# A change to a kernel

A Trainium2 kernel in Tile for eight cores. Each change is traced through the code before it is run; then its result is given, and at the end why.

## The inputs

From the reference program:

~~~python
D_MODEL = 2048
BATCH = 1
SEQ = 256
DEPTH = 1
MIX_WIDTH = D_MODEL
POOL_WIDTH = D_MODEL // 2
POOL_WINDOWS = (2, 4, 8, 16)
N_POOL_GROUPS = len(POOL_WINDOWS)
POOL_GROUP_DIM = POOL_WIDTH // N_POOL_GROUPS
HGRN_WIDTH = MIX_WIDTH - POOL_WIDTH
HGRN_EXPAND = 128
HGRN_HEADS = HGRN_WIDTH // HGRN_EXPAND
HGRN_HEAD_I = HGRN_WIDTH // HGRN_HEADS
HGRN_QK = HGRN_HEADS * HGRN_EXPAND
IN_WIDTH = POOL_WIDTH + 2 * HGRN_QK + 2 * HGRN_WIDTH
CHUNK = 64
D_FF = 5632
N_MOD = 9
EPS = 1e-6
kernel_name = "hybrid_pool_hgrn2_macaron_adaln"
_drawn_inputs = setup_float32
def setup_float32(seed: int = 0) -> dict:
    key = jax.random.key(0)
    ks = jax.random.split(key, 20)
    L, D = DEPTH, D_MODEL
    nrm = jax.random.normal
    return {
        "x": nrm(ks[0], (BATCH, SEQ, D), jnp.float32),
        "c": nrm(ks[1], (BATCH, D), jnp.float32),
        "w_ada": nrm(ks[2], (L, D, N_MOD * D), jnp.float32) * (0.5 * D ** -0.5),
        "b_ada": nrm(ks[3], (L, N_MOD * D), jnp.float32) * 0.01,
        "norm1_w": 1.0 + 0.02 * nrm(ks[4], (L, D), jnp.float32),
        "ffn1_gate": nrm(ks[5], (L, D, D_FF), jnp.float32) * D ** -0.5,
        "ffn1_up": nrm(ks[6], (L, D, D_FF), jnp.float32) * D ** -0.5,
        "ffn1_down": nrm(ks[7], (L, D_FF, D), jnp.float32) * D_FF ** -0.5,
        "norm2_w": 1.0 + 0.02 * nrm(ks[8], (L, D), jnp.float32),
        "w_in": nrm(ks[9], (L, D, IN_WIDTH), jnp.float32) * D ** -0.5,
        "pool_w": nrm(ks[10], (L, N_POOL_GROUPS, POOL_GROUP_DIM, POOL_GROUP_DIM), jnp.float32) * POOL_GROUP_DIM ** -0.5,
        "pool_scale": 1.0 + 0.1 * nrm(ks[11], (L, POOL_WIDTH), jnp.float32),
        "lb_logits": 0.1 * nrm(ks[12], (L + 1, HGRN_QK), jnp.float32),
        "gnorm_w": 1.0 + 0.02 * nrm(ks[13], (L, HGRN_HEAD_I), jnp.float32),
        "w_out": nrm(ks[14], (L, MIX_WIDTH, D), jnp.float32) * MIX_WIDTH ** -0.5,
        "norm3_w": 1.0 + 0.02 * nrm(ks[15], (L, D), jnp.float32),
        "ffn2_gate": nrm(ks[16], (L, D, D_FF), jnp.float32) * D ** -0.5,
        "ffn2_up": nrm(ks[17], (L, D, D_FF), jnp.float32) * D ** -0.5,
        "ffn2_down": nrm(ks[18], (L, D_FF, D), jnp.float32) * D_FF ** -0.5,
        "final_norm_w": 1.0 + 0.02 * nrm(ks[19], (D,), jnp.float32),
    }
def setup_float32(seed=0):
    import zlib
    import numpy as np
    out = dict(_drawn_inputs(seed))
    spreads = {}
    factors = {'b_ada': 5.355,
     'norm1_w': 8.0,
     'norm2_w': 8.0,
     'pool_scale': 9.099,
     'lb_logits': 8.0,
     'gnorm_w': 27.175,
     'norm3_w': 31.44,
     'final_norm_w': 25.599}
    for name, (base, spread) in spreads.items():
        noise = np.random.default_rng([zlib.crc32(name.encode()), seed]).standard_normal(out[name].shape)
        drawn = base * np.exp(spread * noise) if base else spread * noise
        out[name] = __import__('jax').numpy.asarray(drawn.astype(out[name].dtype))
    for name, factor in factors.items():
        out[name] = (out[name] * factor).astype(out[name].dtype)
    return out
def setup_inputs():
    return {k: jnp.asarray(v).astype(jnp.bfloat16) for k, v in setup_float32(0).items()}
~~~

## The kernel

This version passes the check below. Parts that the changes do not touch are left out, as marked.

~~~python
from contextlib import ExitStack
import numpy as np
import ml_dtypes
import concourse.bass as bass
import concourse.tile as tile
from concourse import mybir
BF = mybir.dt.bfloat16
F32 = mybir.dt.float32
AF = mybir.ActivationFunctionType
OP = mybir.AluOpType
AX = mybir.AxisListType
G = [list(range(8))]
D = 2048
EPS = 1e-6
WINDOWS = (2, 4, 8, 16)
LO_LEVELS = (16, 8, 4, 2, 1)
MESH = ("core_a", "core_b", "hbm")
def input_shard_spec():
    return {
        "ffn1_gate": (None, None, MESH),
        "ffn1_up": (None, None, MESH),
        "ffn1_down": (None, MESH, None),
        "ffn2_gate": (None, None, MESH),
        "ffn2_up": (None, None, MESH),
        "ffn2_down": (None, MESH, None),
    }
def _pool_table():
    t = np.arange(256)
    out = np.zeros((4, 256, 256), np.float32)
    for g, w in enumerate(WINDOWS):
        s = t[:, None]
        m = (s <= t[None, :]) & (s > t[None, :] - w)
        out[g] = m / np.minimum(t + 1, w)[None, :]
        out[g] -= np.eye(256)
    return out.astype(ml_dtypes.bfloat16)
def _mask_table():
    p = np.arange(128) % 32
    t = np.arange(32)
    m = np.zeros((128, 6, 32), np.float32)
    for l, b in enumerate(LO_LEVELS):
        same = (p[:, None] // (2 * b)) == (t[None, :] // (2 * b))
        m[:, l] = same & ((p[:, None] % (2 * b)) < b) & ((t[None, :] % (2 * b)) >= b)
    m[:, 5] = p[:, None] == t[None, :]
    return m.astype(ml_dtypes.bfloat16), (np.arange(128)[:, None] // 32 == np.arange(128)[None, :] // 32).astype(ml_dtypes.bfloat16)
def _decay_table():
    cols = []
# ... lines 47 to 55 left out
    for t in range(128):
        v = np.zeros(128, np.float32)
        v[t + 1:] = 1
        cols.append(v)
    for t in range(128):
        v = np.zeros(128, np.float32)
        v[:t + 1] = 1
        cols.append(v)
    return np.stack(cols, 1).astype(ml_dtypes.bfloat16)
def kernel(tc, ins, outs):
    nc = tc.nc
    pid = nc.partition_id()
    t_ident = nc.inline_tensor(np.eye(128, dtype=ml_dtypes.bfloat16), name="c_ident")
    t_pool = nc.inline_tensor(_pool_table(), name="c_pool")
    masks = _mask_table()
    t_mask = nc.inline_tensor(masks[0], name="c_mask")
    t_bmask = nc.inline_tensor(masks[1], name="c_bmask")
    t_decay = nc.inline_tensor(_decay_table(), name="c_decay")
    issued = []
    def load(out, in_, cost):
        d = nc.sync.dma_start(out=out, in_=in_)
        total = cost
        for prev, pc in reversed(issued):
            if total >= 3.3:
                tc.add_manual_dep(
# ... lines 81 to 87 left out
    with tc.sbuf_pool(name="one", bufs=1) as one, tc.sbuf_pool(name="rot", bufs=2) as rot, \
# ... lines 89 to 91 left out
        def S(shape, dt, name):
            return one.tile(shape, dt, name=name)
# ... lines 94 to 97 left out
        def L(shape, dt, name):
            return cur[0].tile(shape, dt, name=name)
        def next_stage(name):
            stage.close()
            cur[0] = stage.enter_context(tc.sbuf_pool(name=name, bufs=1, reuse_waits="tile"))
        ident = S([128, 128], BF, "ident")
# ... lines 104 to 110 left out
        for T in range(2):
# ... lines 112 to 118 left out
        bmask = S([128, 128], BF, "bmask")
        ptab = S([128, 2, 256], BF, "ptab")
        decay = S([128, 1152], BF, "decay")
        xo = L([128, 2, 256], BF, "xo")
        def late_smalls():
            sy = nc.sync.dma_start
            sy(out=xo[:], in_=x_in[:, bass.ds(pid * 256, 256)].rearrange("(a p) d -> p a d", p=128))
            sy(out=smb[0:2, :], in_=own(ins["norm2_w"][0]))
            sy(out=smb[2:4, :], in_=own(ins["norm3_w"][0]))
            sy(out=smb[4:6, :], in_=own(ins["final_norm_w"]))
            sy(out=smb[6:7, :], in_=ins["gnorm_w"][:, :])
            sy(out=smb[7:9, :], in_=ins["lb_logits"][:, bass.ds(pid * 128, 128)])
            sy(out=smb[9:11, :], in_=ins["pool_scale"][0, bass.ds((pid // 2) * 256, 256)].rearrange("(a b) -> a b", b=128))
            sy(out=mask[:], in_=t_mask[:, :, :])
            sy(out=bmask[:], in_=t_bmask[:, :])
            sy(out=ptab[:], in_=t_pool[bass.ds(pid // 2, 1), :, :].rearrange("o (a p) t -> p (o a) t", p=128))
            sy(out=decay[:], in_=t_decay[:, :])
        idle = S([128, 512], BF, "idle")
        nc.gpsimd.memset(idle[:], 0.0)
        def keep_clock(n):
            ps = pmm.tile([128, 512], F32, name="mm")
            for _ in range(n):
                nc.tensor.matmul(ps[:], lhsT=idle[:, 0:128], rhs=idle[:], start=True, stop=True)
        ones = S([128, 128], BF, "ones")
        nc.vector.memset(ones[:], 1.0)
# ... lines 144 to 149 left out
        wd = S([128, 6, D], BF, "wd")
        nc.gpsimd.memset(wd[0:64, 5, :], 0.0)
        xT = S([128, 2, 256], F32, "xT")
        send = [S([128, 8, 256], BF, f"send{T}") for T in range(2)]
        rb = [S([128, 8, 256], BF, f"rb{T}") for T in range(2)]
        ub = [S([128, 8, 260], BF, f"ub{T}") for T in range(2)]
        ub2 = [S([128, 8, 260], BF, f"ub2{T}") for T in range(2)]
        um = [S([128, 260], BF, f"um{T}") for T in range(2)]
        for T in range(2):
            nc.vector.memset(um[T][:], 0.0)
        mrecv = S([128, 8, 4], F32, "mrecv")
        ssrecv = [S([128, 8, 1], F32, f"ssrecv{i}") for i in range(4)]
        mod = S([128, 9, 2], F32, "mod")
        table = nc.scalar.preload_act_table_set
        table("natural_log_exp_and_others")
        cols = S([128, 47], F32, "cols")
        cact = S([128, 16], BF, "cact")
        w_ada = ins["w_ada"][0]
        def ada_load(j):
            w = adap.tile([128, 16, 256], BF, name="wada")
            src = w_ada[:, bass.ds(pid * 256 + j * D, 256)].rearrange("(k p) f -> p k f", p=128)
            for h in range(2):
                load(w[:, 8 * h:8 * h + 8, :], src[:, 8 * h:8 * h + 8, :], 1.6)
            return w
        def ada_mm(j, w):
            ps = pmm.tile([128, 512], F32, name="mm")
            for c in range(2):
                for k in range(16):
                    nc.tensor.matmul(ps[:, c:c + 1], lhsT=w[:, k, 128 * c:128 * c + 128], rhs=cact[:, k:k + 1],
                                     start=k == 0, stop=k == 15)
            for c in range(2):
                b = 16 + 9 * c + j
                nc.vector.tensor_add(out=mod[:, j, c:c + 1], in0=ps[:, c:c + 1], in1=cols[:, b:b + 1])
        wa = [ada_load(1), ada_load(0)]
        pst = pmm.tile([128, 1024], BF, name="mm")
# ... lines 185 to 193 left out
        pst = pmm.tile([128, 1024], BF, name="mm")
        nc.tensor.transpose(pst[:, 0:20], sma[:], ident[0:20, 0:20])
        nc.vector.tensor_copy(out=cols[:, 16:36], in_=pst[:, 0:20])
        def rstd(out, ms, scale):
            nc.scalar.activation(out=out, in_=ms, func=AF.Ln, scale=scale, bias=epsc[:])
            return nc.scalar.activation(out=out, in_=out, func=AF.Exp, scale=-0.5)
        ss0 = L([128, 2], F32, "ss0")
        xnT = L([128, 16, 256], BF, "xnT")
        for T in range(2):
# ... lines 203 to 207 left out
            for q in range(2):
                ps = pgu.tile([128, 8, 128], BF, name="gu")
                for k in range(8):
                    kt = 8 * q + k
                    nc.tensor.transpose(ps[:, k, :], xt[:, T, 128 * kt:128 * kt + 128], ident[:])
                eng = nc.scalar.copy if T + q == 2 else nc.vector.tensor_copy
                eng(out=xnT[:, 8 * q:8 * q + 8, 128 * T:128 * T + 128], in_=ps[:])
        def load_gu(w, gname, uname):
            for e in range(8):
                ks = slice(2 * e, 2 * e + 2)
                for gi, nm in enumerate((gname, uname)):
                    src = ins[nm][0].rearrange("(k p) f -> p k f", p=128)
                    load(w[:, ks, 704 * gi:704 * gi + 704], src[:, ks, :], 1.1)
        def load_down(nm):
            src = ins[nm][0]
            for k in (4, 3, 2, 1, 0):
                load(wd[:, k, :], src[64 + 128 * k:192 + 128 * k, :], 1.6)
            load(wd[64:128, 5, :], src[0:64, :], 0.8)
        def coll(n, shared):
            return tc.collective(replica_groups=G, shared_outs=[s[:] for s in shared], sems=n)
        def gather(cc, i, out, in_, pat="R p f -> S p R f"):
            inc = cc.remote_dma_broadcast_einops(out, in_, remote_sem=cc.sems[i], repeat=pat)
            cc.wait_inc(cc.sems[i], inc, acquire=[out])
        def a2a(cc, i, T):
            inc = cc.remote_dma_broadcast_einops(rb[T][:], send[T][:], remote_sem=cc.sems[i], rearrange="R p S f -> S p R f")
            cc.wait_inc(cc.sems[i], inc, acquire=[rb[T][:]])
        wo = S([128, 3, D], BF, "wo")
        pw = S([128, 256], BF, "pw")
        def tok(T):
            return slice(128 * T, 128 * T + 128)
        def act_in(buf, T, kt, n=128):
            o = 130 * (kt % 2)
            return buf[T][:, kt // 2, o:o + n]
        def reduce_half(T, gate):
            t1 = rot.tile([128, 4, 256], BF, name="t1")
            nc.vector.tensor_add(out=t1[:], in0=rb[T][:, 0:4, :], in1=rb[T][:, 4:8, :])
            yield
            t2 = rot.tile([128, 2, 256], BF, name="t2")
            nc.vector.tensor_add(out=t2[:], in0=t1[:, 0:2, :], in1=t1[:, 2:4, :])
            yield
            t3 = rot.tile([128, 2, 128], F32, name="t3")
            nc.vector.tensor_add(out=t3[:].rearrange("p c t -> p (c t)"), in0=t2[:, 0, :], in1=t2[:, 1, :])
            yield
            for c in range(2):
                nc.vector.scalar_tensor_tensor(out=xT[:, c, tok(T)], in0=t3[:, c, :], scalar=gate[:, c:c + 1],
                                               in1=xT[:, c, tok(T)], op0=OP.mult, op1=OP.add)
        def next_input(cc, i, T, amul, buf):
            for c in range(2):
                nc.vector.tensor_scalar_mul(out=um[T][:, 130 * c:130 * c + 128], in0=xT[:, c, tok(T)], scalar1=amul[:, c:c + 1])
            gather(cc, i, buf[T][:], um[T][:])
        def squares(T):
            sq = rot.tile([128, 2, 128], BF, name="sq")
            nc.scalar.activation(out=sq[:], in_=xT[:, :, tok(T)], func=AF.Square)
            return sq
        def sumsq(sq):
            pss = pmm.tile([128, 512], F32, name="mm")
            for c in range(2):
                nc.tensor.matmul(pss[:, 0:1], lhsT=sq[:, c, :], rhs=ones[:, 0:1], start=c == 0, stop=c == 1)
            return pss
        def next_ss(cc, i, sq, recv):
            pss = sumsq(sq)
            so = rot.tile([128, 1], F32, name="so")
            nc.scalar.copy(out=so[:], in_=pss[:, 0:1])
            gather(cc, i, recv[:], so[:])
        def tok_rstd(src, out):
            nc.vector.tensor_reduce(out=out, in_=src, axis=AX.X, op=OP.add)
            return rstd(out, out, 1.0 / D)
        def bcast_rows(rc, name):
            ps = pmm.tile([128, 512], F32, name="mm")
            dg = rot.tile([128, 128], F32, name="dg")
            nc.vector.tensor_scalar_mul(out=dg[:], in0=identf[:], scalar1=rc)
            nc.tensor.matmul(ps[:, 0:128], lhsT=onesf[:], rhs=dg[:], start=True, stop=True)
            o = S([128, 128], F32, name)
            nc.scalar.copy(out=o[:], in_=ps[:, 0:128])
            return o
        def run(gen, n=99):
            for _ in range(n):
                if next(gen, gen) is gen:
                    return
        half_g = S([128, 2, 2], F32, "half_g")
        amul = S([128, 3, 2], F32, "amul")
        def down(T, engs):
            for q in range(4):
                ps = pgu.tile([128, 2, 2, 128], F32, name="gu")
                n = 0
                for r in range(2):
                    for c in range(2):
                        kt = 2 * (2 * q + r) + c
                        for k in (4, 3, 2, 1, 0, 5):
                            nc.tensor.matmul(ps[:, r, c, :], lhsT=wd[:, k, 128 * kt:128 * kt + 128], rhs=act[:, k, tok(T)],
                                             start=n == 0, stop=n == 23, skip_group_check=True)
                            n += 1
                eng = nc.vector.tensor_copy if engs[q] == "v" else nc.scalar.copy
                eng(out=send[T][:, 2 * q:2 * q + 2, :], in_=ps[:].rearrange("p r c t -> p r (c t)"))
                yield
        shift_cols = um[0][:].rearrange("p (c t) -> p c t", c=2)[:, :, 128]
        with coll(7, [mrecv] + rb + ub + ssrecv[0:2]) as cc:
            ada_mm(0, wa[1])
            keep_clock(5)
            msend = S([128, 4], F32, "msend")
            nc.vector.scalar_tensor_tensor(out=msend[:, 0:2], in0=mod[:, 1, :], scalar=1.0, in1=cols[:, 34:36],
                                           op0=OP.add, op1=OP.mult)
            nc.vector.tensor_copy(out=msend[:, 2:4], in_=mod[:, 0, :])
            gather(cc, 0, mrecv[:], msend[:])
# ... lines 312 to 321 left out
            def silu(**kw):
                nc.scalar.activation(func=AF.Silu, **kw)
            def evac1(i, ps):
                if i == 5:
                    silu(out=sg1[64:128, 4, :], in_=ps[0:64, 0, :])
                    held.append(ps)
                    return
                lo = i - 1 if i else 5
                silu(out=sg1[0:64, i, :], in_=ps[64:128, 0, :])
                silu(out=sg1[64:128, lo, :], in_=ps[0:64, 0, :])
                nc.vector.tensor_mul(out=act[:, i, :], in0=ps[:, 1, :], in1=sg1[:, i, :])
                if i == 0:
                    nc.vector.tensor_mul(out=act[64:128, 5, :], in0=held[0][64:128, 0, :], in1=sg1[64:128, 5, :])
            tiles = [pgu.tile([128, 2, 256], F32, name="gu") for _ in range(6)]
            def mm1(i, kt, st, sp):
                if i < 5:
                    for h in range(2):
                        nc.tensor.matmul(tiles[i][:, h, :], lhsT=gu1[:, kt, 768 * h + 128 * i:768 * h + 128 * i + 128],
                                         rhs=xnT[:, kt, :], start=st and h == 0, stop=sp and h == 1, skip_group_check=True)
                else:
                    nc.tensor.matmul(tiles[i][:, 0, :], lhsT=gu1[:, kt, 640:768], rhs=xnT[:, kt, :],
                                     start=st, stop=sp, skip_group_check=True)
# ... lines 344 to 346 left out
            for n, i in enumerate((5, 4, 3, 2, 1, 0)):
# ... lines 348 to 350 left out
                if n == 2:
                    pst2 = pmm.tile([128, 1024], BF, name="mm")
                    nc.tensor.transpose(pst2[:, 0:11], smb[:], ident[0:11, 0:11])
                    nc.vector.tensor_copy(out=cols[:, 36:47], in_=pst2[:, 0:11])
                    pso = pmm.tile([128, 2, 256], BF, name="mm")
# ... lines 356 to 381 left out
            nc.vector.tensor_scalar_mul(out=half_g[:, 0, :], in0=mod[:, 2, :], scalar1=0.5)
            dn = down(1, "vsss")
            run(dn, 1)
            ada_mm(4, wa[1])
            nc.vector.scalar_tensor_tensor(out=amul[:, 1, :], in0=mod[:, 4, :], scalar=1.0, in1=cols[:, 36:38],
                                           op0=OP.add, op1=OP.mult)
            ada_mm(3, wa[2])
            nc.vector.tensor_copy(out=shift_cols, in_=mod[:, 3, :])
            run(dn, 1)
            run(reduce_half(0, half_g[:, 0, :]))
            next_input(cc, 3, 0, amul[:, 1, :], ub)
            sq = squares(0)
            run(dn, 1)
            next_ss(cc, 4, sq, ssrecv[0])
            run(dn)
            a2a(cc, 2, 1)
            keep_clock(4)
            next_stage("mixer")
            AT = [L([128, 128], BF, f"AT{T}") for T in range(2)]
# ... lines 401 to 403 left out
            def z_mm(T, *slots):
                n = 129 - T
                if T not in za:
                    za[T] = pgu.tile([128, 512], F32, name="gu")
                    zb[T] = pgu.tile([128, 512], F32, name="gu")
# ... lines 409 to 424 left out
            def bias_cols(ps, i):
                nc.vector.tensor_copy(out=bia[:, i:i + 2], in_=ps[:, 0:260].rearrange("p (c t) -> p c t", c=2)[:, :, 128])
                nc.vector.tensor_scalar_mul(out=nbi[:, i:i + 2], in0=bia[:, i:i + 2], scalar1=-1.0)
            def two(ap):
                return ap.rearrange("p (c t) -> p c t", c=2)
            def wide(T, ps, name):
                z = L([128, 2, 128], F32, f"{name}{T}")
                nc.vector.tensor_mul(out=z[:], in0=two(ps[:, 0:260])[:, :, 0:128],
                                     in1=rb2[T][:].unsqueeze(1).broadcast_to([128, 2, 128]))
                return z
            yq, yk, gg, zpt, vt, kkq, E = {}, {}, {}, {}, {}, {}, {}
            yp, yh, eg, vbs = {}, {}, {}, {}
            def chain(T):
# ... lines 438 to 452 left out
                plf = pmm.tile([128, 1024], BF, name="mm")
# ... lines 454 to 464 left out
                for h in range(2):
                    dps = pgu.tile([128, 512], F32, name="gu")
# ... lines 467 to 481 left out
                pd = pgu.tile([128, 512], F32, name="gu")
# ... lines 483 to 513 left out
                po_ = pgu.tile([128, 512], F32, name="gu")
# ... lines 515 to 523 left out
                psn = pmm.tile([128, 512], F32, name="mm")
# ... lines 525 to 531 left out
            def others(T):
                z = wide(T, zb[T], "zgv")
                e = eg[T] = L([128, 128], F32, f"eg{T}")
                nc.scalar.activation(out=e[:], in_=z[:, 0, :], func=AF.Exp, scale=-1.0, bias=nbi[:, 2:3])
                nc.scalar.activation(out=e[:], in_=e[:], func=AF.Ln, bias=1.0)
                nc.scalar.activation(out=e[:], in_=e[:], func=AF.Exp, scale=-1.0)
                vb = vbs[T] = L([128, 128], BF, f"vb{T}")
                nc.vector.tensor_scalar_add(out=vb[:], in0=z[:, 1, :], scalar1=bia[:, 3:4])
                yield
                pv = pmm.tile([128, 1024], BF, name="mm")
                nc.tensor.transpose(pv[:, 0:128], vb[:], ident[:])
                gg[T] = L([128, 128], BF, f"gg{T}")
                nc.vector.scalar_tensor_tensor(out=gg[T][:], in0=z[:, 0, :], scalar=bia[:, 2:3], in1=e[:], op0=OP.add, op1=OP.mult)
                vt[T] = L([128, 128], BF, f"vt{T}")
                nc.vector.tensor_copy(out=vt[T][:], in_=pv[:, 0:128])
            def pool(T):
                zpt[T] = L([128, 128], BF, f"zpt{T}")
                nc.scalar.mul(out=zpt[T][:], in_=zb[T][:, 260:388], mul=rc2[:, T:T + 1])
                yield
                pp = pmm.tile([128, 512], F32, name="mm")
                for s in range(T + 1):
                    nc.tensor.matmul(pp[:, 0:128], lhsT=zpt[s][:], rhs=ptab[:, s, tok(T)], start=s == 0, stop=s == T)
                pl = vbs[T]
                nc.scalar.copy(out=pl[:], in_=pp[:, 0:128])
                yield
                py = pmm.tile([128, 2, 128], F32, name="mm")
                for h in range(2):
                    nc.tensor.matmul(py[:, h, :], lhsT=pw[:, 128 * h:128 * h + 128], rhs=pl[:], start=h == 0, stop=h == 1,
                                     skip_group_check=True)
                yp[T] = L([128, 2, 128], BF, f"yp{T}")
                for h in range(2):
                    nc.scalar.mul(out=yp[T][:, h, :], in_=py[:, h, :], mul=cols[:, 45 + h:46 + h])
            wops = {}
            def w_out_mm(T, part, engs=""):
                for q in range(4):
                    if part == 0:
                        wops[T, q] = pgu.tile([128, 2, 2, 128], F32, name="gu")
                    ps = wops[T, q]
                    for k, y in ((0, yp[T][:, 0, :]), (1, yp[T][:, 1, :])) if part == 0 else ((2, yh[T][:]),):
                        for r in range(2):
                            for c in range(2):
                                kt = 2 * (2 * q + r) + c
                                nc.tensor.matmul(ps[:, r, c, :], lhsT=wo[:, k, 128 * kt:128 * kt + 128], rhs=y,
                                                 start=k == 0 and r + c == 0, stop=k == 2 and r + c == 2, skip_group_check=True)
                    if part == 1:
                        eng = nc.vector.tensor_copy if engs[q] == "v" else nc.scalar.copy
                        eng(out=send[T][:, 2 * q:2 * q + 2, :], in_=ps[:].rearrange("p r c t -> p r (c t)"))
            def row_scale(T):
                tok_rstd(ssrecv[T][:].rearrange("p r o -> p o r"), rc2[:, T:T + 1])
                rb2[T] = bcast_rows(rc2[:, T:T + 1], f"rb2{T}")
# ... lines 582 to 595 left out
            sq = squares(1)
            next_ss(cc, 6, sq, ssrecv[1])
            run(cA, 1)
            bias_cols(zb[0], 2)
            oA = others(0)
            run(oA, 1)
        with coll(6, rb + ub2 + ssrecv[2:4]) as cc:
            wa = [ada_load(5), ada_load(7), ada_load(6)]
            load_gu(gu2, "ffn2_gate", "ffn2_up")
            run(cA, 1)
            run(oA)
            run(cA, 1)
# ... lines 608 to 631 left out
            run(oB)
            run(cB, 1)
            z_mm(1, 4)
            run(cB, 1)
            pB = pool(1)
            run(pB, 1)
            ada_mm(5, wa[0])
            run(cB, 1)
            run(pB, 1)
            ada_mm(7, wa[1])
            nc.vector.scalar_tensor_tensor(out=amul[:, 2, :], in0=mod[:, 7, :], scalar=1.0, in1=cols[:, 38:40],
                                           op0=OP.add, op1=OP.mult)
            ada_mm(6, wa[2])
            nc.vector.tensor_copy(out=shift_cols, in_=mod[:, 6, :])
            run(reduce_half(0, mod[:, 5, :]))
            run(cB)
            run(pB)
            next_input(cc, 2, 0, amul[:, 2, :], ub2)
            sq = squares(0)
            w_out_mm(1, 0)
            next_ss(cc, 3, sq, ssrecv[2])
            w_out_mm(1, 1, "ssss")
            a2a(cc, 1, 1)
            keep_clock(6)
            G_, U_ = (lambda i: 128 * i), (lambda i: 768 + 128 * i)
            MIX = 640
            banksA = [[G_(3), U_(3), MIX], [G_(2), U_(2), U_(4)], [G_(1), U_(1), G_(4)], [G_(0), U_(0)]]
            banksB = [[MIX, G_(4), U_(4)], [G_(3), U_(3), G_(2), U_(2)], [G_(1), U_(1), G_(0), U_(0)]]
            pa = [pgu.tile([128, 512], F32, name="gu") for _ in banksA]
            pb = []
            def gu_mm(T, kt, bs):
                w, n = (130, 129) if T == 0 else (128, 128)
                for b in bs:
                    units = (banksA, banksB)[T][b]
                    for j, o in enumerate(units):
                        nc.tensor.matmul((pa, pb)[T][b][:, w * j:w * j + n], lhsT=gu2[:, kt, o:o + 128],
                                         rhs=act_in(ub2, T, kt, n), start=kt == 0 and j == 0,
                                         stop=kt == 15 and j == len(units) - 1, skip_group_check=True)
            for kt in range(11):
                gu_mm(0, kt, range(4))
            rc3 = S([128, 2], F32, "rc3")
            rb3 = {}
            def row_scale3(T):
                tok_rstd(ssrecv[2 + T][:].rearrange("p r o -> p o r"), rc3[:, T:T + 1])
                rb3[T] = bcast_rows(rc3[:, T:T + 1], f"rb3{T}")
            row_scale3(0)
            run(reduce_half(1, mod[:, 5, :]))
            next_input(cc, 4, 1, amul[:, 2, :], ub2)
            next_ss(cc, 5, squares(1), ssrecv[3])
            for kt in range(11, 16):
                gu_mm(0, kt, range(4))
        next_stage("ffn2")
        load_down("ffn2_down")
        wa8 = ada_load(8)
        b3 = L([128, 11], F32, "b3")
        sg2 = L([128, 6, 256], BF, "sg")
        gmix = L([128, 256], F32, "gmix")
        def evac_mix(T, ps):
            nc.vector.tensor_mul(out=gmix[:, tok(T)], in0=ps, in1=rb3[T][:])
            silu(out=sg2[64:128, 4, tok(T)], in_=gmix[0:64, tok(T)], bias=b3[0:64, 10:11])
        def evac2(i, T, pair):
            lo = i - 1 if i else 5
            gf = rot.tile([128, 2, 128], F32, name="gf")
            if isinstance(pair, tuple):
                for h in range(2):
                    nc.vector.tensor_mul(out=gf[:, h, :], in0=pair[h], in1=rb3[T][:])
            else:
                nc.vector.tensor_mul(out=gf[:], in0=pair, in1=rb3[T][:].unsqueeze(1).broadcast_to([128, 2, 128]))
            bg = b3[:, 2 * i:2 * i + 1]
            silu(out=sg2[0:64, i, tok(T)], in_=gf[64:128, 0, :], bias=bg[64:128, :])
            silu(out=sg2[64:128, lo, tok(T)], in_=gf[0:64, 0, :], bias=bg[0:64, :])
            yield
            nc.vector.scalar_tensor_tensor(out=act[:, i, tok(T)], in0=gf[:, 1, :], scalar=b3[:, 2 * i + 1:2 * i + 2],
                                           in1=sg2[:, i, tok(T)], op0=OP.add, op1=OP.mult)
            if i == 0:
                nc.vector.scalar_tensor_tensor(out=act[64:128, 5, tok(T)], in0=gmix[64:128, tok(T)], scalar=b3[64:128, 10:11],
                                               in1=sg2[64:128, 5, tok(T)], op0=OP.add, op1=OP.mult)
        def evac_all(T, gens):
            prev = None
            for g in gens:
                run(g, 1)
                if prev is not None:
                    run(prev)
                prev = g
            run(prev)
        row_scale3(1)
        table("silu_and_others")
        blk = lambda b, n: pa[b][:, 130 * n:130 * n + 128]
        bcol = lambda b, n: pa[b][:, 0:130 * n].rearrange("p (n t) -> p n t", t=130)[:, :, 128]
        nc.vector.tensor_copy(out=b3[:, 10:11], in_=pa[0][:, 388:389])
        nc.vector.tensor_copy(out=b3[:, 9:10], in_=pa[1][:, 388:389])
        nc.vector.tensor_copy(out=b3[:, 8:9], in_=pa[2][:, 388:389])
        evac_mix(0, blk(0, 2))
        nc.vector.tensor_copy(out=b3[:, 6:8], in_=bcol(0, 2))
        nc.vector.tensor_copy(out=b3[:, 4:6], in_=bcol(1, 2))
        nc.vector.tensor_copy(out=b3[:, 2:4], in_=bcol(2, 2))
        nc.vector.tensor_copy(out=b3[:, 0:2], in_=bcol(3, 2))
        evac_all(0, [evac2(4, 0, (blk(2, 2), blk(1, 2)))] +
                 [evac2(i, 0, two(pa[3 - i][:, 0:260])[:, :, 0:128]) for i in (3, 2, 1, 0)])
        for b in range(3):
            pb.append(pgu.tile([128, 512], F32, name="gu"))
            for kt in range(16):
                gu_mm(1, kt, (b,))
        dnA = down(0, "ssss")
        gens = []
        for b in range(3):
            q4 = pb[b][:].rearrange("p (n t) -> p n t", n=4)
            if b == 0:
                evac_mix(1, q4[:, 0, :])
                gens.append(evac2(4, 1, q4[:, 1:3, :]))
            else:
                i = 5 - 2 * b
                gens.append(evac2(i, 1, q4[:, 0:2, :]))
                gens.append(evac2(i - 1, 1, q4[:, 2:4, :]))
        evac_all(1, gens)
        table("natural_log_exp_and_others")
        rc4 = S([128, 3], F32, "rc4")
        of = L([128, 3, 8, 256], BF, "of")
        def quarter(t, i):
            return t[:].rearrange("p r t -> p (r t)")[:, 1024 * i:1024 * i + 1024].rearrange("p (r t) -> p r t", r=8)
        ranges = ((0, 128, send[0][:], rb[0][:], ub[0], um[0]),
                  (128, 64, quarter(send[1], 0), quarter(rb[1], 0), ub[1], um[1]),
                  (192, 64, quarter(send[1], 1), quarter(rb[1], 1), ub2[0], um[0]))
        def down64(i, engs):
            t0, n, snd = ranges[i][0:3]
            for q in range(2):
                ps = pgu.tile([128, 4, 2, 64], F32, name="gu")
                for m in range(8):
                    kt = 8 * q + m
                    for k in (4, 3, 2, 1, 0, 5):
                        nc.tensor.matmul(ps[:, m // 2, m % 2, :], lhsT=wd[:, k, 128 * kt:128 * kt + 128], rhs=act[:, k, t0:t0 + n],
                                         start=m == 0 and k == 4, stop=m == 7 and k == 5, skip_group_check=True)
                eng = nc.vector.tensor_copy if engs[q] == "v" else nc.scalar.copy
                eng(out=snd[:, 4 * q:4 * q + 4, :], in_=ps[:].rearrange("p r c t -> p r (c t)"))
                yield
        with coll(6, rb + ub + [ub2[0]]) as cc:
            def exchange(i):
                snd, rcv = ranges[i][2:4]
                inc = cc.remote_dma_broadcast_einops(rcv, snd, remote_sem=cc.sems[i], rearrange="R p S f -> S p R f")
                cc.wait_inc(cc.sems[i], inc, acquire=[rcv])
            def finish(i):
                t0, n, _, rcv, dst, msg = ranges[i]
                t1 = rot.tile([128, 4, 256], BF, name="t1")[:, :, 0:2 * n]
                nc.vector.tensor_add(out=t1, in0=rcv[:, 0:4, :], in1=rcv[:, 4:8, :])
                t2 = rot.tile([128, 2, 256], BF, name="t2")[:, :, 0:2 * n]
                nc.vector.tensor_add(out=t2, in0=t1[:, 0:2, :], in1=t1[:, 2:4, :])
                t3 = rot.tile([128, 2, 128], F32, name="t3")[:, :, 0:n]
                nc.vector.tensor_add(out=t3, in0=t2[:, 0, :].rearrange("p (c t) -> p c t", c=2),
                                     in1=t2[:, 1, :].rearrange("p (c t) -> p c t", c=2))
                us = []
                for c in range(2):
                    x = xT[:, c, t0:t0 + n]
                    nc.vector.scalar_tensor_tensor(out=x, in0=t3[:, c, :], scalar=half_g[:, 1, c:c + 1], in1=x,
                                                   op0=OP.mult, op1=OP.add)
                    u = rot.tile([128, 128], BF, name="u")[:, 0:n]
                    nc.vector.tensor_scalar_mul(out=u, in0=x, scalar1=cols[:, 40 + c:41 + c])
                    us.append(u)
                sq = rot.tile([128, 2, 128], BF, name="sq")[:, :, 0:n]
                nc.scalar.activation(out=sq, in_=xT[:, :, t0:t0 + n], func=AF.Square)
                yield
                pt = pgu.tile([128, 256], BF, name="gu")
                for c in range(2):
                    nc.tensor.transpose(pt[0:n, 128 * c:128 * c + 128], us[c], ident[:])
                nc.vector.tensor_copy(out=msg[0:n, 0:256], in_=pt[0:n, :])
                pss = pmm.tile([128, 512], F32, name="mm")
                for c in range(2):
                    nc.tensor.matmul(pss[0:n, 0:1], lhsT=sq[:, c, :], rhs=ones[:, 0:1], start=c == 0, stop=c == 1)
                nc.scalar.copy(out=msg[0:n, 256:258].bitcast(F32), in_=pss[0:n, 0:1])
                gather(cc, 3 + i, dst[0:n].bitcast(F32), msg[0:n, :].bitcast(F32))
            def store(i):
                t0, n, _, _, dst, _ = ranges[i]
                ssg = S([128, 8], F32, f"ssg{i}")
                nc.vector.tensor_copy(out=ssg[0:n, :], in_=dst[0:n].bitcast(F32)[:, :, 128])
                r = rc4[0:n, i:i + 1]
                nc.vector.tensor_reduce(out=r, in_=ssg[0:n, :], axis=AX.X, op=OP.add)
                nc.scalar.activation(out=r, in_=r, func=AF.Ln, scale=1.0 / D, bias=epsc[0:n, :])
                nc.scalar.activation(out=r, in_=r, func=AF.Exp, scale=-0.5)
                nc.vector.tensor_scalar_mul(out=of[0:n, i, 0:5, :], in0=dst[0:n, 0:5, 0:256], scalar1=r)
                nc.scalar.mul(out=of[0:n, i, 5:8, :], in_=dst[0:n, 5:8, 0:256], mul=r)
                nc.sync.dma_start(out=outs[0][0, t0:t0 + n, :], in_=of[0:n, i].rearrange("p r d -> p (r d)"))
            run(dnA)
            exchange(0)
            d1, d2 = down64(1, "ss"), down64(2, "vs")
            run(d1, 1)
            ada_mm(8, wa8)
            nc.vector.tensor_scalar_mul(out=half_g[:, 1, :], in0=mod[:, 8, :], scalar1=0.5)
            run(d1)
            exchange(1)
# ... lines 820 to 833 left out
~~~

## The check

Each version is built for the chip and then run in the instruction-level simulator with its race detector on. The run must end, and the outputs must be finite and agree with the reference within bounds. A version can fail by a data race, a semaphore race, a deadlock, NaN or inf, wrong values, a read of memory that it has not written, or a refusal by the build. The simulator fills memory that was never written with NaN and refuses most reads of bytes that still belong to an earlier tile. Tile gives a tile its slot at its first write; tiles of one tag take their slots in the order in which the code first writes them, while other ready work may be reordered; a deadlock over slots is found when the kernel is built.

## Change 1, to the kernel above

~~~diff
--- before.py
+++ after.py
@@ -61,7 +61,7 @@
         v = np.zeros(128, np.float32)
         v[:t + 1] = 1
         cols.append(v)
-    return np.stack(cols, 1).astype(ml_dtypes.bfloat16)
+    return np.stack(cols, 1).astype(np.uint8)
 def kernel(tc, ins, outs):
     nc = tc.nc
     pid = nc.partition_id()
@@ -119,6 +119,7 @@
         bmask = S([128, 128], BF, "bmask")
         ptab = S([128, 2, 256], BF, "ptab")
         decay = S([128, 1152], BF, "decay")
+        decay8 = L([128, 1152], mybir.dt.uint8, "decay8")
         xo = L([128, 2, 256], BF, "xo")
         def late_smalls():
             sy = nc.sync.dma_start
@@ -132,7 +133,8 @@
             sy(out=mask[:], in_=t_mask[:, :, :])
             sy(out=bmask[:], in_=t_bmask[:, :])
             sy(out=ptab[:], in_=t_pool[bass.ds(pid // 2, 1), :, :].rearrange("o (a p) t -> p (o a) t", p=128))
-            sy(out=decay[:], in_=t_decay[:, :])
+            sy(out=decay8[:], in_=t_decay[:, :])
+            nc.gpsimd.tensor_copy(out=decay[:], in_=decay8[:])
         idle = S([128, 512], BF, "idle")
         nc.gpsimd.memset(idle[:], 0.0)
         def keep_clock(n):
@@ -212,8 +214,8 @@
                     nc.tensor.transpose(ps[:, k, :], xt[:, T, 128 * kt:128 * kt + 128], ident[:])
                 eng = nc.scalar.copy if T + q == 2 else nc.vector.tensor_copy
                 eng(out=xnT[:, 8 * q:8 * q + 8, 128 * T:128 * T + 128], in_=ps[:])
-        def load_gu(w, gname, uname):
-            for e in range(8):
+        def load_gu(w, gname, uname, e0=0, e1=8):
+            for e in range(e0, e1):
                 ks = slice(2 * e, 2 * e + 2)
                 for gi, nm in enumerate((gname, uname)):
                     src = ins[nm][0].rearrange("(k p) f -> p k f", p=128)
@@ -248,9 +250,16 @@
             t3 = rot.tile([128, 2, 128], F32, name="t3")
             nc.vector.tensor_add(out=t3[:].rearrange("p c t -> p (c t)"), in0=t2[:, 0, :], in1=t2[:, 1, :])
             yield
+            add_residual(t3[:], tok(T), gate)
+        def add_residual(total, ts, gate):
             for c in range(2):
-                nc.vector.scalar_tensor_tensor(out=xT[:, c, tok(T)], in0=t3[:, c, :], scalar=gate[:, c:c + 1],
-                                               in1=xT[:, c, tok(T)], op0=OP.mult, op1=OP.add)
+                nc.vector.scalar_tensor_tensor(out=xT[:, c, ts], in0=total[:, c, :], scalar=gate[:, c:c + 1],
+                                               in1=xT[:, c, ts], op0=OP.mult, op1=OP.add)
+        def pe_reduce(parts, n):
+            ps = pmm.tile([128, 512], F32, name="mm")
+            for r in range(8):
+                nc.tensor.matmul(ps[:, 0:2 * n], lhsT=ident[:], rhs=parts[:, r, :], start=r == 0, stop=r == 7)
+            return ps[:, 0:2 * n].rearrange("p (c t) -> p c t", c=2)
         def next_input(cc, i, T, amul, buf):
             for c in range(2):
                 nc.vector.tensor_scalar_mul(out=um[T][:, 130 * c:130 * c + 128], in0=xT[:, c, tok(T)], scalar1=amul[:, c:c + 1])
@@ -293,14 +302,14 @@
                 for r in range(2):
                     for c in range(2):
                         kt = 2 * (2 * q + r) + c
-                        for k in (4, 3, 2, 1, 0, 5):
+                        for k in (3, 2, 4, 1, 0, 5):
                             nc.tensor.matmul(ps[:, r, c, :], lhsT=wd[:, k, 128 * kt:128 * kt + 128], rhs=act[:, k, tok(T)],
                                              start=n == 0, stop=n == 23, skip_group_check=True)
                             n += 1
                 eng = nc.vector.tensor_copy if engs[q] == "v" else nc.scalar.copy
                 eng(out=send[T][:, 2 * q:2 * q + 2, :], in_=ps[:].rearrange("p r c t -> p r (c t)"))
                 yield
-        shift_cols = um[0][:].rearrange("p (c t) -> p c t", c=2)[:, :, 128]
+        shift_cols = [m[:].rearrange("p (c t) -> p c t", c=2)[:, :, 128] for m in um]
         with coll(7, [mrecv] + rb + ub + ssrecv[0:2]) as cc:
             ada_mm(0, wa[1])
             keep_clock(5)
@@ -386,9 +395,9 @@
             nc.vector.scalar_tensor_tensor(out=amul[:, 1, :], in0=mod[:, 4, :], scalar=1.0, in1=cols[:, 36:38],
                                            op0=OP.add, op1=OP.mult)
             ada_mm(3, wa[2])
-            nc.vector.tensor_copy(out=shift_cols, in_=mod[:, 3, :])
+            nc.vector.tensor_copy(out=shift_cols[0], in_=mod[:, 3, :])
             run(dn, 1)
-            run(reduce_half(0, half_g[:, 0, :]))
+            add_residual(pe_reduce(rb[0], 128), tok(0), half_g[:, 0, :])
             next_input(cc, 3, 0, amul[:, 1, :], ub)
             sq = squares(0)
             run(dn, 1)
@@ -600,8 +609,10 @@
             oA = others(0)
             run(oA, 1)
         with coll(6, rb + ub2 + ssrecv[2:4]) as cc:
-            wa = [ada_load(5), ada_load(7), ada_load(6)]
-            load_gu(gu2, "ffn2_gate", "ffn2_up")
+            wa = [ada_load(5), ada_load(7)]
+            load_gu(gu2, "ffn2_gate", "ffn2_up", 0, 3)
+            wa.append(ada_load(6))
+            load_gu(gu2, "ffn2_gate", "ffn2_up", 3, 8)
             run(cA, 1)
             run(oA)
             run(cA, 1)
@@ -636,50 +647,51 @@
             pB = pool(1)
             run(pB, 1)
             ada_mm(5, wa[0])
-            run(cB, 1)
-            run(pB, 1)
             ada_mm(7, wa[1])
             nc.vector.scalar_tensor_tensor(out=amul[:, 2, :], in0=mod[:, 7, :], scalar=1.0, in1=cols[:, 38:40],
                                            op0=OP.add, op1=OP.mult)
-            ada_mm(6, wa[2])
-            nc.vector.tensor_copy(out=shift_cols, in_=mod[:, 6, :])
-            run(reduce_half(0, mod[:, 5, :]))
+            add_residual(pe_reduce(rb[0], 128), tok(0), mod[:, 5, :])
+            next_input(cc, 2, 0, amul[:, 2, :], ub2)
+            sq = squares(0)
+            run(cB, 1)
+            run(pB, 1)
             run(cB)
             run(pB)
-            next_input(cc, 2, 0, amul[:, 2, :], ub2)
-            sq = squares(0)
+            next_ss(cc, 3, sq, ssrecv[2])
             w_out_mm(1, 0)
-            next_ss(cc, 3, sq, ssrecv[2])
-            w_out_mm(1, 1, "ssss")
+            w_out_mm(1, 1, "vsvs")
             a2a(cc, 1, 1)
-            keep_clock(6)
             G_, U_ = (lambda i: 128 * i), (lambda i: 768 + 128 * i)
             MIX = 640
-            banksA = [[G_(3), U_(3), MIX], [G_(2), U_(2), U_(4)], [G_(1), U_(1), G_(4)], [G_(0), U_(0)]]
-            banksB = [[MIX, G_(4), U_(4)], [G_(3), U_(3), G_(2), U_(2)], [G_(1), U_(1), G_(0), U_(0)]]
+            banksA = [[MIX, G_(4), U_(4)], [G_(3), U_(3), G_(2), U_(2)], [G_(1), U_(1), G_(0), U_(0)]]
+            banksB = [[G_(3), U_(3), MIX], [G_(2), U_(2), U_(4)], [G_(1), U_(1), G_(4)], [G_(0), U_(0)]]
             pa = [pgu.tile([128, 512], F32, name="gu") for _ in banksA]
             pb = []
             def gu_mm(T, kt, bs):
-                w, n = (130, 129) if T == 0 else (128, 128)
+                w, n = (128, 128) if T == 0 else (130, 129)
                 for b in bs:
                     units = (banksA, banksB)[T][b]
                     for j, o in enumerate(units):
                         nc.tensor.matmul((pa, pb)[T][b][:, w * j:w * j + n], lhsT=gu2[:, kt, o:o + 128],
                                          rhs=act_in(ub2, T, kt, n), start=kt == 0 and j == 0,
                                          stop=kt == 15 and j == len(units) - 1, skip_group_check=True)
-            for kt in range(11):
-                gu_mm(0, kt, range(4))
             rc3 = S([128, 2], F32, "rc3")
             rb3 = {}
             def row_scale3(T):
                 tok_rstd(ssrecv[2 + T][:].rearrange("p r o -> p o r"), rc3[:, T:T + 1])
                 rb3[T] = bcast_rows(rc3[:, T:T + 1], f"rb3{T}")
+            for kt in range(4):
+                gu_mm(0, kt, range(3))
             row_scale3(0)
+            ada_mm(6, wa[2])
+            nc.vector.tensor_copy(out=shift_cols[1], in_=mod[:, 6, :])
+            for kt in range(4, 9):
+                gu_mm(0, kt, range(3))
             run(reduce_half(1, mod[:, 5, :]))
             next_input(cc, 4, 1, amul[:, 2, :], ub2)
             next_ss(cc, 5, squares(1), ssrecv[3])
-            for kt in range(11, 16):
-                gu_mm(0, kt, range(4))
+            for kt in range(9, 16):
+                gu_mm(0, kt, range(3))
         next_stage("ffn2")
         load_down("ffn2_down")
         wa8 = ada_load(8)
@@ -714,36 +726,47 @@
                     run(prev)
                 prev = g
             run(prev)
-        row_scale3(1)
-        table("silu_and_others")
-        blk = lambda b, n: pa[b][:, 130 * n:130 * n + 128]
-        bcol = lambda b, n: pa[b][:, 0:130 * n].rearrange("p (n t) -> p n t", t=130)[:, :, 128]
-        nc.vector.tensor_copy(out=b3[:, 10:11], in_=pa[0][:, 388:389])
-        nc.vector.tensor_copy(out=b3[:, 9:10], in_=pa[1][:, 388:389])
-        nc.vector.tensor_copy(out=b3[:, 8:9], in_=pa[2][:, 388:389])
-        evac_mix(0, blk(0, 2))
-        nc.vector.tensor_copy(out=b3[:, 6:8], in_=bcol(0, 2))
-        nc.vector.tensor_copy(out=b3[:, 4:6], in_=bcol(1, 2))
-        nc.vector.tensor_copy(out=b3[:, 2:4], in_=bcol(2, 2))
-        nc.vector.tensor_copy(out=b3[:, 0:2], in_=bcol(3, 2))
-        evac_all(0, [evac2(4, 0, (blk(2, 2), blk(1, 2)))] +
-                 [evac2(i, 0, two(pa[3 - i][:, 0:260])[:, :, 0:128]) for i in (3, 2, 1, 0)])
-        for b in range(3):
+        where = {o: (b, j) for b, units in enumerate(banksA) for j, o in enumerate(units)}
+        whereB = {o: (b, j) for b, units in enumerate(banksB) for j, o in enumerate(units)}
+        def block(T, o):
+            b, j = (where, whereB)[T][o]
+            w = 128 + 2 * T
+            return (pa, pb)[T][b][:, w * j:w * j + 128]
+        def bias_col(col, o):
+            b, j = whereB[o]
+            nc.vector.tensor_copy(out=b3[:, col:col + 1], in_=pb[b][:, 130 * j + 128:130 * j + 129])
+        def pair(T, i):
+            (b, j), (b2, j2) = [(where, whereB)[T][o] for o in (G_(i), U_(i))]
+            if b != b2:
+                return block(T, G_(i)), block(T, U_(i))
+            assert j2 == j + 1
+            w = 128 + 2 * T
+            return (pa, pb)[T][b][:, w * j:w * j + 2 * w].rearrange("p (n t) -> p n t", n=2)[:, :, 0:128]
+        pending = []
+        def units(*ids):
+            for i in ids:
+                if i == "mix":
+                    bias_col(10, MIX)
+                    for T in range(2):
+                        evac_mix(T, block(T, MIX))
+                    continue
+                bias_col(2 * i, G_(i))
+                bias_col(2 * i + 1, U_(i))
+                for T in range(2):
+                    g = evac2(i, T, pair(T, i))
+                    run(g, 1)
+                    if pending:
+                        run(pending.pop())
+                    pending.append(g)
+        for b, ids in enumerate((("mix", 3), (2,), (4, 1), (0,))):
             pb.append(pgu.tile([128, 512], F32, name="gu"))
             for kt in range(16):
                 gu_mm(1, kt, (b,))
-        dnA = down(0, "ssss")
-        gens = []
-        for b in range(3):
-            q4 = pb[b][:].rearrange("p (n t) -> p n t", n=4)
             if b == 0:
-                evac_mix(1, q4[:, 0, :])
-                gens.append(evac2(4, 1, q4[:, 1:3, :]))
-            else:
-                i = 5 - 2 * b
-                gens.append(evac2(i, 1, q4[:, 0:2, :]))
-                gens.append(evac2(i - 1, 1, q4[:, 2:4, :]))
-        evac_all(1, gens)
+                row_scale3(1)
+                table("silu_and_others")
+            units(*ids)
+        run(pending.pop())
         table("natural_log_exp_and_others")
         rc4 = S([128, 3], F32, "rc4")
         of = L([128, 3, 8, 256], BF, "of")
@@ -752,6 +775,22 @@
         ranges = ((0, 128, send[0][:], rb[0][:], ub[0], um[0]),
                   (128, 64, quarter(send[1], 0), quarter(rb[1], 0), ub[1], um[1]),
                   (192, 64, quarter(send[1], 1), quarter(rb[1], 1), ub2[0], um[0]))
+        def down_late():
+            tiles = []
+            for ks in ((3, 2, 4, 1), (0, 5)):
+                for q in range(4):
+                    if ks[0] == 3:
+                        tiles.append(pgu.tile([128, 2, 2, 128], F32, name="gu"))
+                    ps = tiles[q]
+                    for r in range(2):
+                        for c in range(2):
+                            kt = 2 * (2 * q + r) + c
+                            for k in ks:
+                                nc.tensor.matmul(ps[:, r, c, :], lhsT=wd[:, k, 128 * kt:128 * kt + 128], rhs=act[:, k, 0:128],
+                                                 start=k == 3 and r + c == 0, stop=k == 5 and r + c == 2, skip_group_check=True)
+                    if ks[0] == 0:
+                        nc.scalar.copy(out=send[0][:, 2 * q:2 * q + 2, :], in_=ps[:].rearrange("p r c t -> p r (c t)"))
+            yield
         def down64(i, engs):
             t0, n, snd = ranges[i][0:3]
             for q in range(2):
@@ -771,20 +810,21 @@
                 cc.wait_inc(cc.sems[i], inc, acquire=[rcv])
             def finish(i):
                 t0, n, _, rcv, dst, msg = ranges[i]
-                t1 = rot.tile([128, 4, 256], BF, name="t1")[:, :, 0:2 * n]
-                nc.vector.tensor_add(out=t1, in0=rcv[:, 0:4, :], in1=rcv[:, 4:8, :])
-                t2 = rot.tile([128, 2, 256], BF, name="t2")[:, :, 0:2 * n]
-                nc.vector.tensor_add(out=t2, in0=t1[:, 0:2, :], in1=t1[:, 2:4, :])
-                t3 = rot.tile([128, 2, 128], F32, name="t3")[:, :, 0:n]
-                nc.vector.tensor_add(out=t3, in0=t2[:, 0, :].rearrange("p (c t) -> p c t", c=2),
-                                     in1=t2[:, 1, :].rearrange("p (c t) -> p c t", c=2))
+                if i == 2:
+                    t3 = pe_reduce(rcv, n)
+                else:
+                    t1 = rot.tile([128, 4, 256], BF, name="t1")[:, :, 0:2 * n]
+                    nc.vector.tensor_add(out=t1, in0=rcv[:, 0:4, :], in1=rcv[:, 4:8, :])
+                    t2 = rot.tile([128, 2, 256], BF, name="t2")[:, :, 0:2 * n]
+                    nc.vector.tensor_add(out=t2, in0=t1[:, 0:2, :], in1=t1[:, 2:4, :])
+                    t3 = rot.tile([128, 2, 128], F32, name="t3")[:, :, 0:n]
+                    nc.vector.tensor_add(out=t3, in0=t2[:, 0, :].rearrange("p (c t) -> p c t", c=2),
+                                         in1=t2[:, 1, :].rearrange("p (c t) -> p c t", c=2))
+                add_residual(t3, slice(t0, t0 + n), half_g[:, 1, :])
                 us = []
                 for c in range(2):
-                    x = xT[:, c, t0:t0 + n]
-                    nc.vector.scalar_tensor_tensor(out=x, in0=t3[:, c, :], scalar=half_g[:, 1, c:c + 1], in1=x,
-                                                   op0=OP.mult, op1=OP.add)
-                    u = rot.tile([128, 128], BF, name="u")[:, 0:n]
-                    nc.vector.tensor_scalar_mul(out=u, in0=x, scalar1=cols[:, 40 + c:41 + c])
+                    u = L([128, n], BF, f"u{i}{c}")[:]
+                    nc.vector.tensor_scalar_mul(out=u, in0=xT[:, c, t0:t0 + n], scalar1=cols[:, 40 + c:41 + c])
                     us.append(u)
                 sq = rot.tile([128, 2, 128], BF, name="sq")[:, :, 0:n]
                 nc.scalar.activation(out=sq, in_=xT[:, :, t0:t0 + n], func=AF.Square)
@@ -809,7 +849,7 @@
                 nc.vector.tensor_scalar_mul(out=of[0:n, i, 0:5, :], in0=dst[0:n, 0:5, 0:256], scalar1=r)
                 nc.scalar.mul(out=of[0:n, i, 5:8, :], in_=dst[0:n, 5:8, 0:256], mul=r)
                 nc.sync.dma_start(out=outs[0][0, t0:t0 + n, :], in_=of[0:n, i].rearrange("p r d -> p (r d)"))
-            run(dnA)
+            run(down_late())
             exchange(0)
             d1, d2 = down64(1, "ss"), down64(2, "vs")
             run(d1, 1)
~~~

### Trace

1. The hunks in order.
 - `_decay_table` returns uint8; new stage tile `decay8` (1152 bytes per partition), loaded by DMA and cast by GpSimd into `decay`.
 - `load_gu` gains `e0`, `e1`.
 - `add_residual` is factored out of `reduce_half`; new `pe_reduce` takes one `mm` PSUM tile.
 - `down` orders k as 3, 2, 4, 1, 0, 5.
 - `shift_cols` becomes a list over `um`; mod 3 goes to entry 0.
 - `pe_reduce` replaces `reduce_half(0, ...)` twice.
 - `ada_load(6)` moves behind three `load_gu` trips; `ada_mm(6)` moves behind four `gu_mm` trips; the mixer tail is reordered and `keep_clock(6)` goes.
 - `banksA` and `banksB` swap, with the 130 width now on T=1.
 - The ffn2 evacuation becomes `units`, in block order mix, 3, 2, 4, 1, 0.
 - `down_late` replaces `down(0, ...)`; `finish` uses `pe_reduce` for i=2, and `u` tiles come from `L`.

2. Decay. Lines 47 to 55 of the file, inside `_decay_table`, are left out, so whether every column is 0 or 1 is not shown; the printed ones are. The DMA is uint8 to uint8, so no cast that needs the GpSimd queue. The cast is SBUF to SBUF on GpSimd, legal there. The tracked dependency runs DMA to copy to readers of `decay`. Nothing printed fails.

3. `pe_reduce`. Trips r=0..7: `start` only at 0, `stop` only at 7, ident 128x128 bf16 against `parts[:, r, :]`, 256 bf16 wide. The output is 256 fp32 = 1024 bytes, half a bank. For i=2 `rcv` is [128, 8, 128], n=64, output 128 columns, view c=2, t=64. `add_residual` reads PSUM as `in0` and SBUF `xT` as `in1`; the Trainium skill (PSUM) allows VectorE one PSUM tensor input. The gate is an SBUF column. Only one group uses the tile, so no other `first_mm` clears its bits. Closed.

4. Is the shift column present when it is used? First exchange: `um[0]` gets mod 3, with 129 columns for T=0. Second exchange: T=0 now reads n=128, so the stale column 128 in `um[0]` is not read. For T=1, `shift_cols[1]` is written from mod 6 before `next_input(cc, 4, 1, ...)` gathers `um[1]`. `gu_mm(1)` reads 129 columns at offset 130*(kt%2): 0..128 or 130..258 of 260. Column 129 is not read. Closed.

5. PSUM widths. T=0: `banksA` units are 128 wide, at most four, 512 fp32, exactly one bank. T=1: at most three units at 130, last end 260+129 = 389. `bias_col` reads 130*j+128, which is 388 at most. `start` fires at kt=0, j=0, and later units at kt=0 overwrite because their bits are clear. Closed.

6. Slots of `gu`. `pa` holds 3 and `pb` takes 4, seven in all; before it was 4+3. The pool line is left out, though six tiles were live in ffn1. Before `pb[3]` is first written, blocks 3, 2, 4, 1 have been issued. `pa[0]` (MIX, G4, U4) and `pa[1]` (G3, U3, G2, U2) then have all their readers, as do `pb[0]` and `pb[1]`. No cycle over slots is visible.

7. Weights for block 6. `ada_load(6)` may wait on an earlier `wada` reader, at worst `ada_mm(5)`. PE work in front of `ada_mm(5)` needs no `gu2`. `gu_mm(0)` for kt 0..3 needs e=0 and 1, loaded ahead. Then `ada_mm(6)`, then kt 4..8. No cycle from the printed lines. `chain` and `z_mm` are partly left out, so their internals are not judged; the moved `cB` and `pB` runs keep their relative order.

8. Evacuation order. `evac2(i, T, pair)` splits gate block i: `silu(out=sg2[0:64, i, tok(T)], in_=gf[64:128, 0, :]` and `silu(out=sg2[64:128, lo, tok(T)], in_=gf[0:64, 0, :]` with `lo = i - 1 if i else 5`. After the yield it multiplies by `in1=sg2[:, i, tok(T)]`, all 128 partitions. So who writes `sg2[64:128, i]`?
 - i=4: `evac_mix`.
 - i=3: `evac2(4)`, lo=3.
 - i=2: `evac2(3)`; i=1: `evac2(2)`; i=0: `evac2(1)`; row 5: `evac2(0)`.
 The old order 4, 3, 2, 1, 0 met all of these.

9. Running `units` by hand.
 - b=0, `units("mix", 3)`: `evac_mix` for T=0 and 1 writes `sg2[64:128, 4]`. For i=3, T=0 the first half writes `sg2[0:64, 3, 0:128]` and `sg2[64:128, 2, 0:128]`; `pending` is empty, then holds it. For T=1 the first half runs, then `run(pending.pop())` runs the second half of (3, T=0), which reads `sg2[:, 3, 0:128]`.
 - b=1, `units(2)`: T=0 first half, then the second half of (3, T=1) reads `sg2[:, 3, 128:256]`; T=1 follows, then the second half of (2, T=0), whose upper half (3) wrote.
 - b=2, `units(4, 1)`: only here does (4, T=0) write `sg2[64:128, 3, 0:128]`.

10. Does something else fill `sg2[64:128, 3]` earlier? `sg2 = L([128, 6, 256], BF, "sg")` is a new tile of stage `ffn2`, and the printed code has no memset of it. `evac2` is not touched by the diff, so its `lo` mapping stands. Could scheduling move (4)'s silu ahead of the read? The write in code follows the read, so Tile records a write-after-read and holds the silu behind the multiply. Every schedule reads 64 partitions by 128 columns of the tile before their first write. Those bytes hold NaN or an earlier stage's data. This does not close.

11. Remaining places. `down_late` starts each tile at k=3, r=c=0 and stops at k=5, r=c=1; its four tiles stay open from the first pass to the second and are then copied to `send[0]`. The k order only permutes the sum. The `u` tiles add about 1 KiB to the `ffn2` stage, names unique by i and c. Nothing further fails.

12. Weighing. One fault is found and it is certain: block 3 is finished before block 4 has supplied the upper half of its gate. It is met at the second half of (3, T=0), before any output could show wrong values or NaN. The forecast is a read of bytes that this tile has never had written.

Verdict before the run: it reads memory that it has not written, or goes out of bounds (chance of passing: 3 in 100).

### Result

The version read memory that it had not written, or went out of bounds.

~~~text
concourse.bass_interp.WorkerFailure: Worker process crashed during simulation: 1 (exit code 1), 3 (exit code 1), 4 (exit code 1), 5 (exit code 1), 6 (exit code 1), 7 (exit code 1), 8 (exit code 1)
Worker 1 raised RuntimeError: Attempt to read data for sbuf tensor sg_1910 (id: 130) accessed memory that's potentially conflicting with
- efq0_1040 (line 99, id: 70)
(The other workers' errors are in this exception's `raised`, and on stderr.)
~~~

## Trying a fix

Steps 9 and 10 found this fault. The message names `sg_1910` (id 130): `sg2`, read where bytes still belong to `efq0_1040` (id 70, line 99). Block 4 must be evacuated before block 3, so `banksB` must complete it first.

~~~diff
--- before.py
+++ after.py
@@ -665,5 +665,5 @@
             MIX = 640
             banksA = [[MIX, G_(4), U_(4)], [G_(3), U_(3), G_(2), U_(2)], [G_(1), U_(1), G_(0), U_(0)]]
-            banksB = [[G_(3), U_(3), MIX], [G_(2), U_(2), U_(4)], [G_(1), U_(1), G_(4)], [G_(0), U_(0)]]
+            banksB = [[G_(4), U_(4), MIX], [G_(3), U_(3), U_(2)], [G_(2), G_(1), U_(1)], [G_(0), U_(0)]]
             pa = [pgu.tile([128, 512], F32, name="gu") for _ in banksA]
             pb = []
@@ -759,5 +759,5 @@
                         run(pending.pop())
                     pending.append(g)
-        for b, ids in enumerate((("mix", 3), (2,), (4, 1), (0,))):
+        for b, ids in enumerate((("mix", 4), (3,), (2, 1), (0,))):
             pb.append(pgu.tile([128, 512], F32, name="gu"))
             for kt in range(16):
~~~

The order mix, 4, 3, 2, 1, 0 supplies each upper half before its multiply, for both T. Banks keep 3, 3, 3 and 2 units; block 2 spans two banks through the tuple path, and block 1 ends at column 388 with 389 unread. `pa[0]` is released before `pb[3]`. No space is added. The left-out decay columns and the unreached ending could still hide a second fault. Chance of passing: 86 in 100.

The patched version passed the check.

The pass confirms that the order mix, 4, 3, 2, 1, 0 supplies every upper half in time, in the simulator, not on a chip. The patch cures the fault. It gives up evacuating block 3 from the first bank. The cause's "so `banksB` must complete it first" is too strong: holding block 3's second half until block 4's first half, for each T, would also meet the rule. But `gf` has only two slots in `rot` (`bufs=2`), and the second half still reads it, so block 3 could not be held for both T at once: block 4's `gf` would then get no slot.

## Why change 1 failed

The rule comes from `lo = i - 1 if i else 5` in `evac2`: the first half of block i + 1 has to come before the second half of block i, in code order, for each T. `evac_mix` does the same for block 4. Before the change both `evac_all` lists went 4, 3, 2, 1, 0, with `evac_mix` in front, and that order protected these lines.

A chip would be harmed too (not run): the multiply would read stale bytes of `sg2[64:128, 3]` and write wrong values to `act[64:128, 3]`, and block 4's silu would come too late.

The trace in hindsight. The steps that decide the case are 8, 9 and 10, and they hold. Recounted figures agree: 389 columns in a 512-column bank, 1024 bytes of `u` tiles, 64 partitions by 128 columns unwritten.

Step 6 on `gu` slots and step 7 on `ada_load(6)` rest on pool lines left out. The build of the failing version finished, which settles both for deadlock there; the pass settles them for the patched version. That version keeps the decay cast, `pe_reduce`, the shift columns and both k orders, so its pass also settles those doubts, for this check only.

To carry over. When a change reorders blocks whose evacuation also writes part of a neighbour's tile, list the writer of each half and confirm that each writer comes before the multiply that reads the whole row.
